# A change to a kernel

A Trainium2 kernel in raw Bass. Each change is traced through the code before it is run; then its result is given, and at the end why.

## The inputs

From the reference program:

~~~python
D_MODEL = 1024
BATCH = 1
SEQ = 2048
DEPTH = 1
PLE_DIM = 256
HG_HEADS = 8
HG_KEY = 128
HG_VAL = 128
HG_KWIDTH = HG_HEADS * HG_KEY
HG_WIDTH = HG_HEADS * HG_VAL
HG_CHUNK = 64
S5_GROUP = 16
S5_WIDTH = 512
S5_GROUPS = S5_WIDTH // S5_GROUP
S5_STATE = 64
DT_MIN = 0.001
DT_MAX = 0.1
NORM_EPS = 1e-6
IN_SIZES = (HG_KWIDTH, HG_KWIDTH, HG_WIDTH, HG_WIDTH, S5_WIDTH, S5_WIDTH, D_MODEL, D_MODEL)
IN_COLS = HG_KWIDTH * 2 + HG_WIDTH * 2 + S5_WIDTH * 2 + D_MODEL * 2
kernel_name = "hybrid_hgrn2_s5_gated_block"
_drawn_inputs = setup_inputs
def setup_inputs(seed: int = 0) -> dict:
    key = jax.random.key(seed)
    ks = jax.random.split(key, 24)
    n = lambda k, shape, scale: jax.random.normal(k, shape, jnp.float32) * scale
    L, G, N, C = DEPTH, S5_GROUPS, S5_STATE, S5_GROUP
    a_im_base = jnp.pi * jnp.arange(N, dtype=jnp.float32)
    return {
        "x": n(ks[0], (BATCH, SEQ, D_MODEL), 1.0),
        "p": n(ks[1], (DEPTH, BATCH, SEQ, PLE_DIM), 1.0),
        "norm_g": 1.0 + n(ks[2], (L, D_MODEL), 0.02),
        "w_in": n(ks[3], (L, D_MODEL, IN_COLS), D_MODEL ** -0.5),
        "hg_lb": n(ks[4], (DEPTH + 1, HG_KWIDTH), 0.1),
        "hg_norm_g": 1.0 + n(ks[5], (L, HG_WIDTH), 0.02),
        "w_o_hg": n(ks[6], (L, HG_WIDTH, D_MODEL), HG_WIDTH ** -0.5),
        "s5_a_re": -0.5 + n(ks[7], (L, G, N), 0.01),
        "s5_a_im": a_im_base[None, None, :] + n(ks[8], (L, G, N), 0.01),
        "s5_log_dt": jax.random.uniform(ks[9], (L, G), jnp.float32, math.log(DT_MIN), math.log(DT_MAX)),
        "s5_b_re": n(ks[10], (L, G, N, C), (2.0 * C) ** -0.5),
        "s5_b_im": n(ks[11], (L, G, N, C), (2.0 * C) ** -0.5),
        "s5_c_re": n(ks[12], (L, G, C, N), N ** -0.5),
        "s5_c_im": n(ks[13], (L, G, C, N), N ** -0.5),
        "s5_d": n(ks[14], (L, G, C), 1.0),
        "w_glu": n(ks[15], (L, S5_WIDTH, 2 * S5_WIDTH), S5_WIDTH ** -0.5),
        "b_glu": n(ks[16], (L, 2 * S5_WIDTH), 0.01),
        "w_o_s5": n(ks[17], (L, S5_WIDTH, D_MODEL), S5_WIDTH ** -0.5),
        "w_out": n(ks[18], (L, D_MODEL, D_MODEL), D_MODEL ** -0.5),
        "ple_norm_g": 1.0 + n(ks[19], (L, D_MODEL), 0.02),
        "w_ple": n(ks[20], (L, PLE_DIM, D_MODEL), PLE_DIM ** -0.5),
        "w_ple_gate": n(ks[21], (L, D_MODEL, D_MODEL), D_MODEL ** -0.5),
        "final_norm_g": 1.0 + n(ks[22], (D_MODEL,), 0.02),
    }
def setup_inputs(seed=0):
    import zlib
    import numpy as np
    out = dict(_drawn_inputs(seed))
    spreads = {}
    factors = {'norm_g': 4.389,
     'hg_norm_g': 60.724,
     's5_a_re': 64.0,
     's5_a_im': 52.616,
     's5_log_dt': 53.472,
     's5_b_re': 64.0,
     's5_b_im': 64.0,
     's5_c_re': 64.0,
     's5_c_im': 64.0,
     'b_glu': 168.24,
     'ple_norm_g': 200.0,
     'final_norm_g': 22.472,
     'p': 3.542,
     'w_ple': 3.544,
     'w_ple_gate': 5.042}
    for name, (base, spread) in spreads.items():
        noise = np.random.default_rng([zlib.crc32(name.encode()), seed]).standard_normal(out[name].shape)
        drawn = base * np.exp(spread * noise) if base else spread * noise
        out[name] = __import__('jax').numpy.asarray(drawn.astype(out[name].dtype))
    for name, factor in factors.items():
        out[name] = (out[name] * factor).astype(out[name].dtype)
    return out
~~~

## The kernel

This version passes the check below. Parts that the changes do not touch are left out, as marked.

~~~python
from contextlib import ExitStack
import concourse.bass as bass
from concourse import mybir
F32 = mybir.dt.float32
F32R = mybir.dt.float32r
U32 = mybir.dt.uint32
ALU = mybir.AluOpType
ACT = mybir.ActivationFunctionType
ds = bass.ds
P = 128
SEQ = 2048
D = 1024
KT = D // P
TT = 512
NT = SEQ // TT
HEADS = 8
CH = 64
NCH = TT // CH
NPAIR = TT // P
# ... lines 20 to 25 left out
GC = 16
NS = 64
SC = 8
NCK = SEQ // SC
# ... lines 30 to 43 left out
    def sb(self, name, shape, dt=F32):
        return self.stack.enter_context(self.nc.sbuf_tensor(f"{self.tag}_{name}", shape, dt))
    def ps(self, name, shape=(P, TT)):
        return self.stack.enter_context(self.nc.psum_tensor(f"{self.tag}_{name}", list(shape), F32))
    def sem(self, name):
        s = self.stack.enter_context(self.nc.semaphore(f"{self.tag}_{name}"))
        self.nums.append(s.num)
        return s
# ... lines 52 to 68 left out
    for half, src in enumerate(blocks):
# ... lines 70 to 74 left out
    for half in range(2):
        sp.wait_ge(c["prefetched"][half], 16 * number + 16)
        sp.sem_inc(raw_in[half], 16)
def phase_norm_in(nc, c, a, u_hi, u_lo):
    FIRST = 4
    with Bufs(nc, "n0") as m:
# ... lines 81 to 83 left out
        u = m.sb("u", [P, 4, TT])
        lb2 = m.sb("lb2", [P, 2, HEADS])
        lbm = m.sb("lbm", [P, HEADS])
        lbs = m.sb("lbs", [P, HEADS])
        ms = m.ps("ms", (P, NT, TT))
        first_in, x_in = [m.sem(f"first_in{i}") for i in range(FIRST)], [m.sem(f"x_in{i}") for i in range(1, NT)]
        small_in = m.sem("small_in")
        sq_done, ms_done, ln_done, rstd_done = (m.sem(n) for n in ("sq", "ms", "ln", "rstd"))
        u_done, hi_done, lo_done = (m.sem(n) for n in ("u", "hi", "lo"))
        ones_done, lb_done, lbe_done = m.sem("ones"), m.sem("lb"), m.sem("lbe")
        mk = m.sem("masks")
        block = m.block()
        @block.sync
        def _(sp):
            for i in range(FIRST):
                ks = slice(i * KT // FIRST, (i + 1) * KT // FIRST)
                sp.dma_start(xs[:, 0, ks], a["x"][:, ks, 0:TT]).then_inc(first_in[i], 16)
            for dst, src in ((c["norm_g"][:], a["norm_g"]), (c["ple_g"][:], a["ple_norm_g"]),
                             (c["fin_g"][:], a["final_norm_g"]), (c["hg_g"][:], a["hg_norm_g"]),
                             (c["b_glu"][:], a["b_glu"]), (lb2[:], a["hg_lb"])):
                sp.dma_start(dst, src).then_inc(small_in, 16)
            for t in range(1, NT):
                if t >= 3:
                    sp.wait_ge(u_done, KT * (t - 2))
                sp.dma_start(xs[:, t % 3], a["x"][:, :, t * TT:(t + 1) * TT]).then_inc(x_in[t - 1], 16)
            prefetch(sp, c, [a["w_in"][FB], a["w_in"][GB]])
        @block.gpsimd
        def _(pool):
            pool.memset(c["ones"][:], 1.0).then_inc(ones_done, 1)
            pool.memset(c["ident"][:], 0.0).then_inc(mk, 1)
            pool.memset(c["causal"][:], 1.0).then_inc(mk, 1)
            pool.memset(c["restart"][:], 1.0).then_inc(mk, 1)
            pool.wait_ge(mk, 3)
            pool.affine_select(out=c["ident"][:], in_=c["ident"][:], compare_op=ALU.not_equal, fill=1.0,
                               base=0, pattern=[[-1, P]], channel_multiplier=1).then_inc(mk, 1)
# ... lines 119 to 126 stand in the diff
            for n in range(NT * KT):
                t, k = n // KT, n % KT
                pe.wait_ge(sq_done, n + 1)
                pe.matmul(ms[:, t], c["ones"][:], sq[:, n % 2], start=k == 0, stop=k == KT - 1).then_inc(ms_done, 1)
        @block.scalar
        def _(act):
            def square(n):
                t, k = n // KT, n % KT
                if t == 0 and k % (KT // FIRST) == 0:
                    act.wait_ge(first_in[k // (KT // FIRST)], 16)
                elif k == 0:
                    act.wait_ge(x_in[t - 1], 16)
                if n >= 2:
                    act.wait_ge(ms_done, n - 1)
                act.activation(sq[:, n % 2], xs[:, t % 3, k], ACT.Square).then_inc(sq_done, 1)
            def one_over_rms(t):
                act.wait_ge(ms_done, KT * (t + 1))
                if t >= 2:
                    act.wait_ge(u_done, KT * (t - 1))
                act.activation(rstd[:, t % 2], ms[:, t], ACT.Ln, scale=1.0 / D, bias=c["eps"][:]).then_inc(ln_done, 1)
                act.wait_ge(ln_done, t + 1)
                act.activation(rstd[:, t % 2], rstd[:, t % 2], ACT.Exp, scale=-0.5).then_inc(rstd_done, 1)
            for k in range(KT):
                square(k)
            act.preload_act_table_set("natural_log_exp_and_others")
            act.wait_ge(lb_done, 1)
            one_over_rms(0)
            act.wait_ge(lb_done, 3)
            act.activation(lb2[:], lb2[:], ACT.Exp).then_inc(lbe_done, 1)
            for t in range(NT):
                for k in range(KT):
                    n = t * KT + k
                    act.wait_ge(u_done, n + 1)
                    act.activation(u_hi[:, k, t * TT:(t + 1) * TT], u[:, n % 4], ACT.Copy).then_inc(hi_done, 1)
                    if t + 1 < NT and k < KT // 2:
# ... lines 162 to 166 left out
        def _(dve):
            def split_lo(n):
                t, k = n // KT, n % KT
                dve.wait_ge(hi_done, n + 1)
                at = slice(t * TT, (t + 1) * TT)
                dve.tensor_tensor(u_lo[:, k, at], u[:, n % 4], u_hi[:, k, at].bitcast(F32), ALU.subtract).then_inc(lo_done, 1)
            dve.memset(c["eps"][:], EPS).then_inc(lb_done, 1)
            dve.wait_ge(small_in, 16 * 6)
            dve.tensor_tensor(lbm[:], lb2[:, 0], lb2[:, 1], ALU.max).then_inc(lb_done, 1)
            dve.wait_ge(lb_done, 2)
            dve.tensor_tensor(lb2[:], lb2[:], lbm[:].rearrange("p (a h) -> p a h", a=1).to_broadcast([P, 2, HEADS]),
                              ALU.subtract).then_inc(lb_done, 1)
            for t in range(NT):
                dve.wait_ge(rstd_done, t + 1)
                for k in range(KT):
                    n = t * KT + k
                    if n >= 4:
                        dve.wait_ge(lo_done, n - 3)
                    dve.scalar_tensor_tensor(u[:, n % 4], xs[:, t % 3, k], c["norm_g"][:, k:k + 1], rstd[:, t % 2],
                                             ALU.mult, ALU.mult).then_inc(u_done, 1)
                    if n >= 2:
                        split_lo(n - 2)
                if t == 0:
                    dve.wait_ge(lbe_done, 1)
                    dve.tensor_tensor(lbs[:], lb2[:, 0], lb2[:, 1], ALU.add).then_inc(lb_done, 1)
                    dve.wait_ge(lb_done, 4)
                    dve.reciprocal(lbs[:], lbs[:]).then_inc(lb_done, 1)
                    dve.wait_ge(lb_done, 5)
                    dve.tensor_tensor(c["lb"][:], lb2[:, 0], lbs[:], ALU.mult).then_inc(lb_done, 1)
                    dve.wait_ge(lb_done, 6)
                    dve.tensor_scalar(c["omlb"][:], c["lb"][:], -1.0, 1.0, ALU.mult, ALU.add).then_inc(lb_done, 1)
                    dve.tensor_scalar(c["nomlb"][:], c["lb"][:], 1.0, None, ALU.subtract).then_inc(lb_done, 1)
            split_lo(NT * KT - 2)
            split_lo(NT * KT - 1)
def phase_hgrn(nc, c, a, u_hi, u_lo):
    STEPS = HEADS * NT
    KIND = [FB, GB, IB, QB]
    with Bufs(nc, "hg") as m:
        raw = c["raw"]
        w_hi = m.sb("w_hi", [P, 4, KT, P], F32R)
        w_lo = m.sb("w_lo", [P, 4, KT, P], F32R)
# ... lines 208 to 215 stand in the diff
        ivn = m.sb("ivn", [P, NPAIR, P])
        sT = m.sb("sT", [P, NPAIR, P])
        osq = m.sb("osq", [P, TT])
# ... lines 219 to 225 stand in the diff
        pf, pg, pi, pq = (m.ps(n) for n in ("pf", "pg", "pi", "pq"))
        pk, pv, psc, po = (m.ps(n) for n in ("pk", "pv", "psc", "po"))
        raw_in = [m.sem(f"raw_in{i}") for i in range(2)]
        w_hi_done, w_lo_done, proj_done = m.sem("w_hi"), m.sem("w_lo"), m.sem("proj")
        turned, kv_done, o_done, ms_done = (m.sem(n) for n in ("turned", "kv", "o", "ms"))
        sigf, sigg, iv_done, lf_done = (m.sem(n) for n in ("sigf", "sigg", "ivc", "lfd"))
        coef_done, e2_done, e1_done = m.sem("coefd"), m.sem("e2"), m.sem("e1")
        ivn_done, osq_done, ln_done, rstd_done = (m.sem(n) for n in ("ivn", "osqd", "ln", "rstdd"))
# ... lines 234 to 240 stand in the diff
        def heads(engine, head):
            head(0, True, False)
            with engine.Fori(1, HEADS - 1) as h:
                head(h, False, False)
            head(HEADS - 1, False, True)
        @block.sync
        def _(sp):
            def head(h, first, last):
                for kind in range(2 if first else 0, 4):
                    sp.wait_ge(w_lo_done, h * 4 + kind - 1)
                    sp.dma_start(raw[:, kind % 2], a["w_in"][ds(h + KIND[kind], 1)].rearrange("a p k c -> (a p) k c")
                                 ).then_inc(raw_in[kind % 2], 16)
            prefetched(sp, c, 0, raw_in)
            heads(sp, head)
            sp.wait_ge(w_lo_done, HEADS * 4)
            prefetch(sp, c, [a["w_in"][UB], a["w_in"][UB + 1]])
            sp.wait_ge(y_done, STEPS)
            sp.dma_start(a["o_gated"][HEADS - 1, :, (NT - 1) * TT:], y[:]).then_inc(last_out, 16)
            sp.wait_ge(last_out, 16)
        @block.gpsimd
        def _(pool):
            def head(h, first, last):
                for t in range(NT - 1 if last else NT):
                    pool.wait_ge(y_done, h * NT + t + 1)
                    pool.dma_start(a["o_gated"][ds(h, 1), :, t * TT:(t + 1) * TT].rearrange("a p n -> (a p) n"),
                                   y[:]).then_inc(o_out, 16)
            pool.memset(sT[:], 0.0).then_inc(zeroed, 1)
            heads(pool, head)
            pool.wait_ge(o_out, 16 * STEPS - 16)
        @block.tensor
        def _(pe):
            def project(n, t, kind, new_weights):
                if new_weights:
                    pe.wait_ge(w_lo_done, n + kind + 1)
                out = (pf, pg, pi, pq)[kind]
                at = slice(t * TT, (t + 1) * TT)
                for k in range(KT):
                    ins = split_matmuls(pe, out[:], w_hi[:, kind, k], w_lo[:, kind, k], u_hi[:, k, at], u_lo[:, k, at],
# ... lines 279 to 319 stand in the diff
                pe.matmul(psc[:], ones_r[:], osq_lo[:], start=False, stop=True).then_inc(ms_done, 1)
            def head(h, first, last):
                for t in range(NT):
                    n = h * NT + t
                    recur = not (first and t == 0)
                    if recur:
                        pe.wait_ge(sigf, n)
                    project(n, t, 0, t == 0)
                    if recur:
                        turn(n - 1, first and t == 1)
                        pe.wait_ge(sg_done, n)
                    project(n, t, 1, t == 0)
                    if recur:
                        outer(n - 1)
                    project(n, t, 2, t == 0)
                    if recur:
                        attend(n - 1, first and t == 1)
                    project(n, t, 3, t == 0)
                    if recur:
                        mean_square(n - 1)
            heads(pe, head)
            turn(STEPS - 1, False)
            outer(STEPS - 1)
            attend(STEPS - 1, False)
            mean_square(STEPS - 1)
        @block.scalar
        def _(act):
            def round_weights(h, kind):
                act.wait_ge(raw_in[kind % 2], (h * 2 + kind // 2 + 1) * 16)
                act.activation(w_hi[:, kind], raw[:, kind % 2], ACT.Copy).then_inc(w_hi_done, 1)
            def turned_iv(s):
                act.wait_ge(turned, s * 3 * NPAIR + 2 * NPAIR)
                act.activation(ivn[:].rearrange("p a n -> p (a n)"), pv[:], ACT.Copy).then_inc(ivn_done, 1)
            def norm(s, first):
                act.wait_ge(o_done, (s + 1) * NPAIR)
                if not first:
                    act.wait_ge(yn_done, s)
                act.activation(osq[:], po[:], ACT.Square).then_inc(osq_done, 1)
# ... lines 358 to 360 left out
                act.activation(osq[:], psc[:], ACT.Ln, scale=1.0 / P, bias=c["eps"][:]).then_inc(ln_done, 1)
                act.wait_ge(ln_done, s + 1)
                act.activation(osq[:], osq[:], ACT.Exp, scale=-0.5).then_inc(rstd_done, 1)
            def head(h, first, last):
                for t in range(NT):
# ... lines 366 to 369 left out
                    if recur:
                        act.wait_ge(ke_done, n)
                    act.activation(sig[:], pf[:], ACT.Sigmoid).then_inc(sigf, 1)
                    if split:
                        round_weights(h + 1, 0)
                    if recur:
                        turned_iv(n - 1)
                    act.wait_ge(proj_done, n * 4 + 2)
                    if not first or t >= 2:
                        act.wait_ge(y_done, n - 1)
                    act.activation(sg[:, t % 2], pg[:], ACT.Sigmoid).then_inc(sigg, 1)
                    act.preload_act_table_set("natural_log_exp_and_others")
                    act.wait_ge(lfin_done, n + 1)
                    act.activation(lf[:], lf[:], ACT.Ln).then_inc(lf_done, 1)
                    if split:
                        round_weights(h + 1, 1)
                    act.wait_ge(arg_done, n + 1)
                    act.activation(coef[:], coef[:], ACT.Exp).then_inc(coef_done, 1)
                    act.wait_ge(d_done, n + 1)
                    act.activation(b[:], lf[:], ACT.Exp, scale=-1.0).then_inc(e2_done, 1)
                    act.activation(lf[:], lf[:], ACT.Exp).then_inc(e1_done, 1)
                    act.wait_ge(proj_done, n * 4 + 3)
                    act.activation(iv[:], pi[:], ACT.Copy).then_inc(iv_done, 1)
                    if split:
                        round_weights(h + 1, 2)
                    if recur:
                        norm(n - 1, first and t == 1)
                    if split:
                        act.wait_ge(proj_done, n * 4 + 4)
                        round_weights(h + 1, 3)
            act.activation(ones_r[:], c["ones"][:], ACT.Copy).then_inc(ones_done, 1)
            for kind in range(4):
                round_weights(0, kind)
            heads(act, head)
            turned_iv(STEPS - 1)
            norm(STEPS - 1, False)
        @block.vector
        def _(dve):
# ... lines 408 to 413 stand in the diff
                dve.tensor_tensor(w_lo[:, kind], raw[:, kind % 2], w_hi[:, kind].bitcast(F32),
                                  ALU.subtract).then_inc(w_lo_done, 1)
            def turned_scores(s):
                dve.wait_ge(turned, (s + 1) * 3 * NPAIR)
                dve.tensor_copy(ken[:].rearrange("p a n -> p (a n)"), pk[:]).then_inc(ken_done, 1)
                dve.copy_predicated(sT[:], c["causal"][:].rearrange("p (a n) -> p a n", a=1).to_broadcast([P, NPAIR, P]).bitcast(U32),
# ... lines 420 to 438 stand in the diff
            def gate(s, h, t):
                dve.wait_ge(rstd_done, s + 1)
                if not (isinstance(s, int) and s == 0):
                    dve.wait_ge(o_out, s * 16)
                dve.scalar_tensor_tensor(y[:], po[:], c["hg_g"][:, ds(h, 1)], osq[:], ALU.mult, ALU.mult).then_inc(yn_done, 1)
                dve.wait_ge(yn_done, s + 1)
                dve.tensor_tensor(y[:], y[:], sg[:, t % 2], ALU.mult).then_inc(y_done, 1)
            def head(h, first, last):
                for t in range(NT):
                    n = h * NT + t
                    recur = not (first and t == 0)
                    split = t == NT - 1 and not last
                    if recur:
                        dve.wait_ge(qe_done, n)
                    dve.wait_ge(sigf, n + 1)
                    dve.tensor_scalar(lf[:], sig[:], c["omlb"][:, ds(h, 1)], c["lb"][:, ds(h, 1)], ALU.mult,
                                      ALU.add).then_inc(lfin_done, 1)
                    if split:
                        split_weights(h + 1, 0)
                    if recur:
                        turned_scores(n - 1)
                        carry_state(n - 1, t == 1)
                    dve.wait_ge(sigg, n + 1)
                    dve.tensor_tensor(sg[:, t % 2], pg[:], sg[:, t % 2], ALU.mult).then_inc(sg_done, 1)
                    dve.wait_ge(lf_done, n + 1)
                    dve.tensor_tensor_scan(b[:], c["restart"][:], lf[:], 0.0, ALU.mult, ALU.add).then_inc(scan_done, 1)
                    if split:
                        split_weights(h + 1, 1)
                    dve.wait_ge(scan_done, n + 1)
                    dve.wait_ge(r_done, 2 * n + 1)
                    dve.tensor_tensor(col(R[:, 1:NCH + 1]), ends, mids, ALU.subtract).then_inc(r_done, 1)
                    dve.wait_ge(r_done, 2 * n + 2)
                    dve.tensor_tensor(col(coef[:]), col(R[:, 0:NCH]), mids, ALU.add).then_inc(arg_done, 1)
                    dve.tensor_tensor(chunks(lf), chunks(b), mids.to_broadcast([P, NCH, CH]), ALU.subtract).then_inc(d_done, 1)
# ... lines 473 to 490 stand in the diff
            dve.wait_ge(zeroed, 1)
            heads(dve, head)
            turned_scores(STEPS - 1)
            carry_state(STEPS - 1, False)
            split_square(STEPS - 1)
            gate(STEPS - 1, HEADS - 1, NT - 1)
def phase_s5(nc, c, a, u_hi, u_lo):
    NB, U_BLOCKS, Z_BLOCKS = 24, S5KT, 2 * S5KT
    NL = 2 * SC + 1
    NW = NCK // NT
    with Bufs(nc, "s5") as m:
        raw = c["raw"]
        w_hi = m.sb("w_hi", [P, 2, KT, P], F32R)
        w_lo = m.sb("w_lo", [P, 2, KT, P], F32R)
        stage = m.sb("stage", [P, NT, TT])
        are, aim, dt = m.sb("are", [P, PAIRS]), m.sb("aim", [P, PAIRS]), m.sb("dt", [P, PAIRS])
        bre, bim = m.sb("bre", [P, PAIRS, GC]), m.sb("bim", [P, PAIRS, GC])
        cre, cim = m.sb("cre", [P, PAIRS, GC]), m.sb("cim", [P, PAIRS, GC])
        dd = m.sb("dd", [GC, 2, PAIRS])
        kk = m.sb("kk", [P, NL])
        nn = m.sb("nn", [P, NCK])
        adt, turns = m.sb("adt", [P, PAIRS]), m.sb("turns", [P, PAIRS])
        mag, tn = m.sb("mag", [P, PAIRS, NL]), m.sb("tn", [P, PAIRS, NL])
        lr, li = m.sb("lr", [P, PAIRS, NL]), m.sb("li", [P, PAIRS, NL])
        den, nr = m.sb("den", [P, PAIRS]), m.sb("nr", [P, PAIRS])
        sr, si, st = m.sb("sr", [P, PAIRS]), m.sb("si", [P, PAIRS]), m.sb("st", [P, PAIRS])
        rho = m.sb("rho", [P, PAIRS])
        f_hi, f_lo = m.sb("f_hi", [P, PAIRS]), m.sb("f_lo", [P, PAIRS])
        bb = m.sb("bb", [P, 2, GC])
        X = m.sb("X", [P, 2, SC, GC])
        Z = m.sb("Z", [P, 2, SC + 1, GC])
        mt = m.sb("mt", [P, SC + 1, GC])
        w_in_t = m.sb("w_in_t", [P, 2, P])
        msb = m.sb("msb", [GC, 2, SC, GC])
# ... lines 525 to 532 left out
        py = [m.ps(f"py{q}") for q in range(2)]
# ... lines 534 to 537 left out
        sig_done, staged, stored = m.sem("sig"), m.sem("staged"), m.pool_dma_sem("stored")
# ... lines 539 to 541 left out
        xz_done, turned_done, msb_done, intra_in = m.sem("xz"), m.sem("turned"), m.sem("msb_d"), m.sem("intra_in")
# ... lines 543 to 558 left out
        def _(sp):
            def load_weights(b, r):
                sp.dma_start(raw[:, r], a["w_in"][ds(b + UB, 1)].rearrange("a p k c -> (a p) k c")).then_inc(raw_in[r], 16)
            def load_u(p, r):
                for q in range(2):
                    src = a["us"][ds(p * 2 + q, 1)].rearrange("a c j n -> (a j) c n")
                    sp.dma_start(U[:, r, q], src).then_inc(u_in[r], 16)
            def body(b, p, r, first, last):
# ... lines 567 to 579 left out
                for j in range(SC):
                    rows = slice(j * GC, (j + 1) * GC)
                    sp.dma_start(w_intra[rows, r, :, j * GC:P], msb[:, :, 0:SC - j].rearrange("c q j d -> c q (j d)")
                                 ).then_inc(intra_in, 16)
            prefetched(sp, c, 1, raw_in)
            for dst, src in ((are[:], a["s5_a_re"]), (aim[:], a["s5_a_im"]), (bre[:], a["s5_b_re"]), (bim[:], a["s5_b_im"]),
                             (cre[:], a["s5_c_re"]), (cim[:], a["s5_c_im"]), (dd[:], a["s5_d"]),
                             (dt[0:NS], a["s5_log_dt"][0:1].to_broadcast([NS, PAIRS])),
                             (dt[NS:P], a["s5_log_dt"][1:2].to_broadcast([NS, PAIRS]))):
# ... lines 589 to 597 left out
        def _(pool):
# ... lines 599 to 607 left out
            def store_y(p, r):
                pool.wait_ge(gelu_done, p + 1)
                for q in range(2):
                    dst = a["ys"][ds(p * 2 + q, 1)].rearrange("a c j n -> (a j) c n")
                    pool.dma_start(dst, ysb[:, r, q]).then_inc(ys_out[r], 16)
            def body(b, p, r, first, last):
                if p is not None and not first:
                    store_y(p - 1, 1 - r)
                for t in range(NT):
# ... lines 617 to 620 left out
                    else:
                        out = a["silu_z"][b - U_BLOCKS:b - U_BLOCKS + 1] if p is None else a["gates"][ds(p, 1)]
# ... lines 623 to 630 left out
        def _(pe):
            def project(b, r, t, first, ks=range(KT)):
                if not first and ks[0] == 0:
                    pe.wait_ge(staged, (b - 1) * NT + t + 1)
                at = slice(t * TT, (t + 1) * TT)
                for k in ks:
                    ins = split_matmuls(pe, ps[t][:], w_hi[:, r, k], w_lo[:, r, k], u_hi[:, k, at], u_lo[:, k, at],
                                        k == 0, k == KT - 1)
                if ks[-1] == KT - 1:
                    ins.then_inc(proj_done, 1)
            def body(b, p, r, first, last):
# ... lines 642 to 645 left out
                if p is not None:
# ... lines 647 to 649 left out
                    for q in range(2):
                        pe.transpose(px[:, q * P:(q + 1) * P], X[:, q].rearrange("p j c -> p (j c)"), c["ident"][:])
                    for q in range(2):
                        rows = slice(q * NS, (q + 1) * NS)
                        for k in range(2):
                            ins = pe.matmul(py[q][0:GC, NCK:NCK + P], bb[rows, k],
                                            Z[rows, k, 0:SC].rearrange("p j c -> p (j c)"), start=k == 0, stop=k == 1)
                    ins.then_inc(mats_done, 1)
                project(b, r, 1, head, range(3, KT))
                project(b, r, 2, head, range(0, 2))
                if p is not None:
# ... lines 661 to 664 left out
                    for k in range(2):
                        for q in range(2):
                            ins = pe.matmul(pin[q * NS:(q + 1) * NS, k * NCK:(k + 1) * NCK], w_in_t[:, k, q * NS:(q + 1) * NS],
                                            U[:, r, q], start=True, stop=True)
                    ins.then_inc(pin_done, 1)
                project(b, r, 2, head, range(2, KT))
                project(b, r, 3, head)
                if p is not None:
# ... lines 673 to 676 left out
                    for k in range(2):
                        for q in range(2):
                            rows = slice(q * NS, (q + 1) * NS)
                            ins = pe.matmul(py[q][:, 0:NCK], Z[rows, k, 1:SC + 1].rearrange("p j c -> p (j c)"),
                                            Hp[rows, k], start=False, stop=k == 1)
                    ins.then_inc(y_done, 1)
            slots(pe, body)
        @block.scalar
        def _(act):
            n_par = [0]
            def par(ins):
                n_par[0] += 1
                ins.then_inc(par_act, 1)
# ... lines 690 to 692 left out
            def gelu(p, r):
# ... lines 694 to 696 left out
                for q in range(2):
                    ins = act.activation(ysb[:, r, q], py[q][:, 0:NCK], ACT.Gelu_apprx_tanh)
                ins.then_inc(gelu_done, 1)
# ... lines 700 to 732 left out
        def _(dve):
            def split_weights(b, r):
                dve.wait_ge(w_hi_done, b + 1)
                dve.tensor_tensor(w_lo[:, r], raw[:, r], w_hi[:, r].bitcast(F32), ALU.subtract).then_inc(w_lo_done, 1)
            n_par = [0]
            def par(ins):
                n_par[0] += 1
                ins.then_inc(par_dve, 1)
                dve.wait_ge(par_dve, n_par[0])
            def parameters():
                bk = lambda x: x[:].rearrange("p (a b) -> p a b", b=1).to_broadcast([P, PAIRS, NL])
                bn = kk[:].rearrange("p (a b) -> p a b", a=1).to_broadcast([P, PAIRS, NL])
# ... lines 745 to 751 left out
                par(dve.tensor_scalar(li[:], tn[:], MAGIC, MAGIC, ALU.add, ALU.subtract))
                par(dve.tensor_tensor(tn[:], tn[:], li[:], ALU.subtract))
                par(dve.tensor_scalar(lr[:], tn[:], 0.25, None, ALU.add))
                par(dve.tensor_scalar(li[:], lr[:], MAGIC, MAGIC, ALU.add, ALU.subtract))
                dve.tensor_tensor(lr[:], lr[:], li[:], ALU.subtract).then_inc(chain, 1)
                dve.wait_ge(chain, 1)
                par(dve.tensor_copy(li[:], tn[:]))
                par(dve.tensor_scalar(f_hi[:], at(tn, SC), 192.0, 192.0, ALU.add, ALU.subtract))
                par(dve.tensor_tensor(f_lo[:], at(tn, SC), f_hi[:], ALU.subtract))
# ... lines 761 to 766 left out
                par(dve.tensor_tensor(den[:], den[:], st[:], ALU.add))
                par(dve.reciprocal(den[:], den[:]))
                par(dve.tensor_scalar(nr[:], at(lr, 1), 1.0, None, ALU.subtract))
                par(dve.tensor_tensor(sr[:], nr[:], are[:], ALU.mult))
                par(dve.tensor_tensor(st[:], at(li, 1), aim[:], ALU.mult))
                par(dve.tensor_tensor(sr[:], sr[:], st[:], ALU.add))
# ... lines 773 to 775 left out
                par(dve.tensor_tensor(si[:], si[:], st[:], ALU.subtract))
                par(dve.tensor_tensor(si[:], si[:], den[:], ALU.mult))
            LINKS = 38
            def pair(p, r, first):
                n = [0]
                def link(ins):
                    n[0] += 1
                    ins.then_inc(chain, 1)
                    dve.wait_ge(chain, p * LINKS + (n[0] + 1))
                pc = ds(p, 1)
                power = lambda x, j0, nj: x[:, pc, j0:j0 + nj].rearrange("p a j -> p j a").to_broadcast([P, nj, GC])
                chan = lambda x, nj: x.to_broadcast([P, nj, GC])
                sin, cos = trig[:, 0], trig[:, 1]
                def matrices():
# ... lines 790 to 793 left out
                    link(dve.scalar_tensor_tensor(bb[:, 0], flat(bre), sr[:, pc], mt[:, 0], ALU.mult, ALU.subtract))
                    link(dve.tensor_scalar(mt[:, 0], flat(bim), sr[:, pc], None, ALU.mult))
                    link(dve.scalar_tensor_tensor(bb[:, 1], flat(bre), si[:, pc], mt[:, 0], ALU.mult, ALU.add))
# ... lines 797 to 799 left out
                    link(dve.tensor_tensor(X[:, 0], X[:, 0], mt[:, 0:SC], ALU.subtract))
                    link(dve.tensor_tensor(X[:, 1], power(lr, rev, SC), chan(bb[:, 1:2], SC), ALU.mult))
                    link(dve.tensor_tensor(mt[:, 0:SC], power(li, rev, SC), chan(bb[:, 0:1], SC), ALU.mult))
                    link(dve.tensor_tensor(X[:, 1], X[:, 1], mt[:, 0:SC], ALU.add))
                    link(dve.tensor_tensor(Z[:, 0], power(lr, 0, SC + 1), chan(cre[:, pc], SC + 1), ALU.mult))
                    link(dve.tensor_tensor(mt[:], power(li, 0, SC + 1), chan(cim[:, pc], SC + 1), ALU.mult))
                    link(dve.tensor_tensor(Z[:, 0], Z[:, 0], mt[:], ALU.subtract))
                    link(dve.tensor_tensor(Z[:, 1], power(lr, 0, SC + 1), chan(cim[:, pc], SC + 1), ALU.mult))
                    link(dve.tensor_tensor(mt[:], power(li, 0, SC + 1), chan(cre[:, pc], SC + 1), ALU.mult))
                    link(dve.scalar_tensor_tensor(Z[:, 1].rearrange("p j c -> p (j c)"), Z[:, 1].rearrange("p j c -> p (j c)"),
                                                  -1.0, mt[:].rearrange("p j c -> p (j c)"), ALU.mult, ALU.subtract))
                    dve.sem_inc(xz_done, 1)
                def angles():
                    link(dve.tensor_scalar(t1[:], nn[:], f_hi[:, pc], None, ALU.mult))
                    link(dve.tensor_scalar(t2[:], t1[:], MAGIC, MAGIC, ALU.add, ALU.subtract))
                    link(dve.tensor_tensor(t1[:], t1[:], t2[:], ALU.subtract))
                    link(dve.scalar_tensor_tensor(t1[:], nn[:], f_lo[:, pc], t1[:], ALU.mult, ALU.add))
                    link(dve.tensor_scalar(t2[:], t1[:], MAGIC, MAGIC, ALU.add, ALU.subtract))
                    link(dve.tensor_tensor(sin, t1[:], t2[:], ALU.subtract))
                    link(dve.tensor_scalar(t1[:], sin, 0.25, None, ALU.add))
                    link(dve.tensor_scalar(t2[:], t1[:], MAGIC, MAGIC, ALU.add, ALU.subtract))
                    dve.tensor_tensor(cos, t1[:], t2[:], ALU.subtract).then_inc(ang_done, 1)
                def taps():
# ... lines 823 to 825 left out
                    for q in range(2):
                        src = py[q][0:GC, NCK:NCK + P]
                        dve.tensor_copy(msb[:, q, 1:SC].rearrange("c j d -> c (j d)"), src[:, GC:P])
                        dve.scalar_tensor_tensor(msb[:, q, 0], c["ident"][0:GC, 0:GC], dd[:, q, pc], src[:, 0:GC],
                                                 ALU.mult, ALU.add).then_inc(msb_done, 1)
                def states():
# ... lines 832 to 836 left out
                    link(dve.tensor_tensor(xt[:, 0], xt[:, 0], t1[:], ALU.add))
                    link(dve.tensor_tensor(xt[:, 1], im, cos, ALU.mult))
                    link(dve.tensor_tensor(t2[:], re, sin, ALU.mult))
                    link(dve.tensor_tensor(xt[:, 1], xt[:, 1], t2[:], ALU.subtract))
                    for k in range(2):
                        link(dve.tensor_tensor_scan(xt[:, k], rho[:, pc].to_broadcast([P, NCK]), xt[:, k], 0.0, ALU.mult, ALU.add))
# ... lines 843 to 845 left out
                    link(dve.tensor_tensor(Hp[:, 0, 1:], Hp[:, 0, 1:], t1[:, 0:last], ALU.subtract))
                    link(dve.tensor_tensor(Hp[:, 1, 1:], xt[:, 0, 0:last], sin[:, 0:last], ALU.mult))
                    link(dve.tensor_tensor(t2[:, 0:last], xt[:, 1, 0:last], cos[:, 0:last], ALU.mult))
                    link(dve.tensor_tensor(Hp[:, 1, 1:], Hp[:, 1, 1:], t2[:, 0:last], ALU.add))
                    assert n[0] == LINKS
                    dve.sem_inc(hp_done, 1)
                return matrices, angles, taps, states
            def body(b, p, r, first, last):
                if p is not None:
                    matrices, angles, taps, states = pair(p, r, first)
# ... lines 856 to 866 left out
                if p is not None:
                    taps()
                    states()
# ... lines 870 to 875 left out
        self.bank, self.use = bank, use
def phase_tail(nc, c, a):
# ... lines 878 to 887 left out
    with Bufs(nc, "t") as m:
# ... lines 889 to 916 left out
        r_set, r_hi_done, r_done = m.sem("r_set"), m.sem("r_hi"), m.sem("r_done")
# ... lines 918 to 944 left out
        def following(sec, body, t, i, by):
# ... lines 946 to 950 left out
            both = seq + nxt
            return both[at + by] if at + by < len(both) else None
# ... lines 953 to 971 left out
        def y_source(k, t):
            return a["ys"].rearrange("(k g) c j n -> k (g c) j n", k=S5KT)[k, :, :, ds(t * (TT // SC), TT // SC)]
        @block.sync
        def _(sp):
# ... lines 976 to 980 left out
            def load_ein(sec, i, t_data):
                src, js = {"glu": (a["silu_z"], [i]), "os5": (a["gates"][KT:2 * KT], [2 * i, 2 * i + 1]),
                           "ohg": (a["gates"][0:KT], [i])}.get(sec, (None, []))
                for j in js:
# ... lines 985 to 989 left out
                    sp.dma_start(ein[:, quarter], src[j, :, ds(t_data * TT, TT)]).then_inc(ein_in[quarter], 16)
# ... lines 991 to 1026 left out
        def _(pool):
            def load_xa(n, half, what, k, t):
# ... lines 1029 to 1032 left out
                elif what == "o":
                    src = a["o_gated"][k, :, ds(t * TT, TT)]
                else:
                    src = a["p"][:, k, ds(t * TT, TT)]
                pool.dma_start(xa[:, half], src).then_inc(xa_in[half], 16)
            def load_h(t):
                pool.dma_start(h[:], a["x"][:, :, ds(t * TT, TT)]).then_inc(h_in, 16)
            def store(t):
                for k in range(KT):
                    pool.wait_ge(fin_done, t * KT + k + 1)
                    pool.sem_inc(pool_waits, 1)
                    pool.dma_start(a["out"][k, :, ds(t * TT, TT)], h[:, k]).then_inc(stored, 16)
# ... lines 1045 to 1082 left out
        def _(pe):
# ... lines 1084 to 1088 left out
            def unit(sec, t, body, u, i, first, last):
                pe.wait_ge(w_lo_done, u + 1)
                kt, half = KTS[sec], parity(sec, body, t, i)
                def input_ready(k):
                    if sec == "ohg":
                        pe.wait_ge(x_lo_done, x_number(t - 1, not first, "o", k)[0] + 1)
                    elif sec == "out":
                        pe.wait_ge(r_done, r_index("ohg", t, body, k) + 1)
                    elif sec == "os5":
                        pe.wait_ge(r_done, r_index("glu", t, body, k) + 1)
# ... lines 1099 to 1103 left out
                for bl in range(KT // kt):
# ... lines 1105 to 1108 left out
                    for k in range(kt):
                        if i == 0 and bl == 0:
                            input_ready(k)
                        at = slice((bl * kt + k) * P, (bl * kt + k + 1) * P)
                        ins = split_matmuls(pe, ps[x.bank][:], w_hi[:, half, at], w_lo[:, half, at], hi[:, k], lo[:, k],
                                            k == 0, k == kt - 1)
                    ins.then_inc(filled[x.bank], 1)
# ... lines 1116 to 1122 left out
        def _(act):
# ... lines 1124 to 1154 left out
            def unit(sec, t, body, u, i, first, last):
                blocks = KT // KTS[sec]
                for bl in range(blocks):
# ... lines 1158 to 1180 left out
                    elif sec == "pgate":
                        act.wait_ge(filled[x.bank], x.use + 1)
                        n, half = r_index(sec, t, body, j), slot(sec, body, j, "r")
                        act.wait_ge(r_done, n - 1)
# ... lines 1185 to 1187 left out
                        act.wait_ge(r_done, n + 1)
# ... lines 1189 to 1208 left out
        def _(dve):
            def split_weights(number, half):
                dve.wait_ge(w_hi_done, number + 1)
                dve.tensor_tensor(w_lo[:, half], raw[:, half], w_hi[:, half].bitcast(F32), ALU.subtract).then_inc(w_lo_done, 1)
            def hi_number(sec, t, body, j):
                return j if not body else t * 12 + (4 + (0 if sec == "ohg" else 8) + j)
            def split_r(sec, t, body, j):
                half, buf = slot(sec, body, j, "r"), acts_z if sec == "glu" else acts_b
                dve.wait_ge(r_hi_done, hi_number(sec, t, body, j) + 1)
                dve.tensor_tensor(buf[1][:, j], r[:, half], buf[0][:, j].bitcast(F32), ALU.subtract).then_inc(r_done, 1)
            def add_square(number, start, sums):
# ... lines 1220 to 1224 left out
                else:
                    dve.wait_ge(summed, number)
                    dve.tensor_tensor(sumsq[:], sumsq[:], sq[:], ALU.add).then_inc(summed, 1)
# ... lines 1228 to 1234 left out
            def split_norm(t, k):
                dve.wait_ge(n_hi_done, t * KT + k + 1)
                dve.tensor_tensor(acts_a[1][:, k], xn[:, k % 2], acts_a[0][:, k].bitcast(F32), ALU.subtract).then_inc(n_lo_done, 1)
            def unit(sec, t, body, u, i, first, last):
# ... lines 1239 to 1247 left out
                for bl in range(blocks):
# ... lines 1249 to 1251 left out
                    if sec == "glu" and bl == 1:
                        n, half = r_index(sec, t, body, i), slot(sec, body, i, "r")
                        gate = tile(sec, t, j - 1, body)
                        if body or i >= 2:
                            dve.wait_ge(r_done, n - 1)
                        dve.wait_ge(drained[gate.bank], gate.use + 1)
                        dve.wait_ge(filled[x.bank], x.use + 1)
                        dve.scalar_tensor_tensor(r[:, half], p_, c["b_glu"][:, i:i + 1], sgb[:, i % 2], ALU.add, ALU.mult
# ... lines 1260 to 1270 left out
                    elif sec == "ohg":
                        n, half = r_index(sec, t, body, j), slot(sec, body, j, "r")
                        dve.wait_ge(r_done, n - 1)
# ... lines 1274 to 1277 left out
                        dve.tensor_tensor(r[:, half], r[:, half], mp[:, j], ALU.add).then_inc(r_set, 1)
                        while_rounded()
                        split_r(sec, t, body, j)
                    elif sec == "out":
# ... lines 1282 to 1284 left out
                        dve.tensor_tensor(h[:, j], p_, h[:, j], ALU.add).then_inc(drained[x.bank], 1)
                        add_square(t * 16 + j, j == 0, t * 2)
                    elif sec == "pgate":
# ... lines 1288 to 1291 left out
                        dve.tensor_tensor(h[:, j], h[:, j], r[:, half], ALU.add).then_inc(r_done, 1)
# ... lines 1293 to 1301 left out
            def split_x(t, body, what, k):
# ... lines 1303 to 1309 left out
                dve.tensor_tensor(lo, src, hi, ALU.subtract).then_inc(x_lo_done, 1)
# ... lines 1311 to 1322 left out
def build(nc, a):
    with ExitStack() as keep, Bufs(nc, "c") as m:
        Bufs.keep = keep
        c = dict(norm_g=m.sb("norm_g", [P, KT]), ple_g=m.sb("ple_g", [P, KT]), fin_g=m.sb("fin_g", [P, KT]),
                 hg_g=m.sb("hg_g", [P, HEADS]), b_glu=m.sb("b_glu", [P, KT]), lb=m.sb("lb", [P, HEADS]),
                 omlb=m.sb("omlb", [P, HEADS]), nomlb=m.sb("nomlb", [P, HEADS]), eps=m.sb("eps", [P, 1]),
                 ones=m.sb("ones", [P, P]), ident=m.sb("ident", [P, P]), causal=m.sb("causal", [P, P]),
# ... lines 1330 to 1356 left out
    half = glu.shape[0] // 2
# ... lines 1358 to 1378 left out
~~~

## The check

Each version is built for the chip and then run in the instruction-level simulator with its race detector on. The run must end, and the outputs must be finite and agree with the reference within bounds. A version can fail by a data race, a semaphore race, a deadlock, NaN or inf, wrong values, a read of memory that it has not written, or a refusal by the build. The simulator fills memory that was never written with NaN and refuses most reads of bytes that still belong to an earlier tile. The race detector takes semaphore waits and drains, with what follows from them, as order. Queue order serves between TensorE's matmuls and transposes, except in the row-tile case below; on another engine it does not order a compute instruction's write after an earlier compute instruction's read, whatever the distance. It also counts as data races, when nothing orders them, two engines on one PSUM bank and 32-partition quadrant, reads included; two matmuls from different row tiles of one tiling mode into one bank and quadrant; and two Pool instructions in which different Q7 cores both read or both write the same 16 partitions, the cores being counted from each operand's start partition. A wait on an engine's compute instruction covers its earlier compute instructions. Most reads of SBUF or PSUM bytes last written under another tensor's name are refused, padding included.

## Change 1, to the kernel above

~~~diff
--- before.py
+++ after.py
@@ -119,8 +119,6 @@
             pool.affine_select(out=c["causal"][:], in_=c["causal"][:], compare_op=ALU.is_ge, fill=0.0,
                                base=0, pattern=[[1, P]], channel_multiplier=-1).then_inc(mk, 1)
             pool.memset(c["restart"][:].rearrange("p (n j) -> p n j", j=CH)[:, :, 0:1], 0.0).then_inc(mk, 1)
-            pool.wait_ge(mk, 5)
-            pool.memset(c["causal"][0:CH, CH:P], 0.0).then_inc(mk, 1)
         @block.tensor
         def _(pe):
             pe.wait_ge(ones_done, 1)
@@ -208,8 +206,8 @@
         sig = m.sb("sig", [P, TT])
         lf = m.sb("lf", [P, TT])
         b = m.sb("b", [P, TT])
-        qe = m.sb("qe", [P, TT])
-        ke = m.sb("ke", [P, TT])
+        qe = m.sb("qe", [P, NPAIR, 3, CH])
+        ke = m.sb("ke", [P, NPAIR, 3, CH])
         iv = m.sb("iv", [P, TT])
         sg = m.sb("sg", [P, 2, TT])
         ken = m.sb("ken", [P, NPAIR, P])
@@ -219,7 +217,7 @@
         osq_hi, osq_lo = m.sb("osq_hi", [P, TT], F32R), m.sb("osq_lo", [P, TT], F32R)
         ones_r = m.sb("ones_r", [P, P], F32R)
         y = m.sb("y", [P, TT])
-        S = m.sb("S", [P, NCH, P])
+        S = m.sb("S", [P, NPAIR, P])
         G = m.sb("G", [P, P])
         R = m.sb("R", [P, NCH + 1])
         coef = m.sb("coef", [P, NCH])
@@ -234,7 +232,8 @@
         ken_done, masked, states, sg_done = (m.sem(n) for n in ("kend", "masked", "states", "sgd"))
         lfin_done, scan_done, arg_done, d_done = (m.sem(n) for n in ("lfin", "scan", "arg", "d"))
         ke_done, qe_done, yn_done, y_done = (m.sem(n) for n in ("ked", "qed", "yn", "yd"))
-        r_done, g_done = m.sem("r"), m.sem("g")
+        k_near_done, k_far_done, q_near_done, q_far_done = (m.sem(n) for n in ("knear", "kfar", "qnear", "qfar"))
+        r_done, g_done, psc_zeroed = m.sem("r"), m.sem("g"), m.sem("psc_zeroed")
         osq_hi_done, osq_lo_done, ones_done = m.sem("osq_hi_d"), m.sem("osq_lo_d"), m.sem("ones_d")
         zeroed, o_out, last_out = m.sem("zeroed"), m.pool_dma_sem("o_out"), m.sem("last_out")
         block = m.block()
@@ -279,41 +278,40 @@
                                         k == 0, k == KT - 1)
                 ins.then_inc(proj_done, 1)
             def turn(s, first):
-                pe.wait_ge(ke_done, s + 1)
+                pe.wait_ge(k_far_done, s + 1)
                 if not first:
-                    pe.wait_ge(g_done, s * NCH)
+                    pe.wait_ge(g_done, s * NPAIR)
                 for p in range(NPAIR):
                     at = slice(p * P, (p + 1) * P)
-                    pe.transpose(pk[:, at], ke[:, at], c["ident"][:]).then_inc(turned, 1)
+                    pe.transpose(pk[:, at], ke[:, p, 1:3].rearrange("p a j -> p (a j)"), c["ident"][:]).then_inc(turned, 1)
                 pe.wait_ge(iv_done, s + 1)
                 for p in range(NPAIR):
                     at = slice(p * P, (p + 1) * P)
                     pe.transpose(pv[:, at], iv[:, at], c["ident"][:]).then_inc(turned, 1)
-                pe.wait_ge(qe_done, s + 1)
+                pe.wait_ge(q_far_done, s + 1)
+                pe.wait_ge(psc_zeroed, 1)
                 if not first:
                     pe.wait_ge(ln_done, s)
                 for p in range(NPAIR):
-                    at = slice(p * P, (p + 1) * P)
-                    pe.matmul(psc[:, at], ke[:, at], qe[:, at], start=True, stop=True).then_inc(turned, 1)
+                    near, both = slice(p * P + CH, (p + 1) * P), slice(p * P, (p + 1) * P)
+                    pe.matmul(psc[0:CH, both], ke[:, p, 0], qe[:, p, 0:2].rearrange("p a j -> p (a j)"), start=True, stop=True)
+                    pe.matmul(psc[CH:P, near], ke[:, p, 2], qe[:, p, 2], start=True, stop=True).then_inc(turned, 1)
             def outer(s):
                 pe.wait_ge(ken_done, s + 1)
                 pe.wait_ge(ivn_done, s + 1)
-                for j in range(NCH):
-                    rows = slice(j % 2 * CH, j % 2 * CH + CH)
-                    out = (pk, pv)[j % 2][:, j // 2 * P:j // 2 * P + P]
-                    ins = pe.matmul(out, ken[rows, j // 2], ivn[rows, j // 2], start=True, stop=True)
+                for p in range(NPAIR):
+                    ins = pe.matmul(pk[:, p * P:(p + 1) * P], ken[:, p], ivn[:, p], start=True, stop=True)
                 ins.then_inc(kv_done, 1)
             def attend(s, first):
                 pe.wait_ge(masked, s + 1)
                 if not first:
                     pe.wait_ge(yn_done, s)
                 for p in range(NPAIR):
-                    for j in (2 * p, 2 * p + 1):
-                        pe.wait_ge(states, s * NCH + j + 1)
-                        at = slice(j * CH, (j + 1) * CH)
-                        pe.matmul(po[:, at], S[:, j], qe[:, at], start=j % 2 == 0, stop=False, skip_group_check=True)
-                    pe.matmul(po[:, p * P:(p + 1) * P], ivn[:, p], sT[:, p], start=False, stop=True,
-                              skip_group_check=True).then_inc(o_done, 1)
+                    pe.wait_ge(states, s * NPAIR + p + 1)
+                    at = slice(p * P, (p + 1) * P)
+                    pe.matmul(po[:, at], S[:, p], qe[:, p, 0:2].rearrange("p a j -> p (a j)"), start=True, stop=False,
+                              skip_group_check=True)
+                    pe.matmul(po[:, at], ivn[:, p], sT[:, p], start=False, stop=True, skip_group_check=True).then_inc(o_done, 1)
             def mean_square(s):
                 pe.wait_ge(osq_lo_done, s + 1)
                 pe.matmul(psc[:], ones_r[:], osq_hi[:], start=True, stop=False)
@@ -408,6 +406,8 @@
             mids = b[:].rearrange("p (n j) -> p n j", j=CH)[:, :, CH // 2 - 1:CH // 2]
             ends = b[:].rearrange("p (n j) -> p n j", j=CH)[:, :, CH - 1:CH]
             chunks = lambda x: x[:].rearrange("p (n j) -> p n j", j=CH)
+            half = lambda x, i: x[:].rearrange("p (a b j) -> p a b j", b=2, j=CH)[:, :, i]
+            second = coef[:].rearrange("p (a b) -> p a b", b=2)[:, :, 1:2].to_broadcast([P, NPAIR, CH])
             col = lambda x: x.rearrange("p (n a) -> p n a", a=1)
             def split_weights(h, kind):
                 dve.wait_ge(w_hi_done, h * 4 + kind + 1)
@@ -420,19 +420,16 @@
                                     psc[:].rearrange("p (a n) -> p a n", a=NPAIR)).then_inc(masked, 1)
             def carry_state(s, new_head):
                 dve.wait_ge(kv_done, s + 1)
-                for j in range(NCH):
-                    kv = (pk, pv)[j % 2][:, j // 2 * P:j // 2 * P + P]
-                    if new_head and j == 0:
+                for p in range(NPAIR):
+                    kv = pk[:, p * P:(p + 1) * P]
+                    if new_head and p == 0:
                         dve.memset(S[:, 0], 0.0).then_inc(states, 1)
-                        dve.wait_ge(states, s * NCH + 1)
                         dve.tensor_copy(G[:], kv).then_inc(g_done, 1)
                         continue
-                    if j == 0:
-                        dve.wait_ge(coef_done, s + 1)
-                    dve.wait_ge(g_done, s * NCH + j)
-                    dve.tensor_scalar(S[:, j], G[:], coef[:, j:j + 1], None, ALU.mult).then_inc(states, 1)
-                    dve.wait_ge(states, s * NCH + j + 1)
-                    dve.tensor_tensor(G[:], kv, S[:, j], ALU.add).then_inc(g_done, 1)
+                    dve.wait_ge(g_done, s * NPAIR + p)
+                    dve.tensor_scalar(S[:, p], G[:], coef[:, 2 * p:2 * p + 1], None, ALU.mult).then_inc(states, 1)
+                    dve.wait_ge(states, s * NPAIR + p + 1)
+                    dve.scalar_tensor_tensor(G[:], S[:, p], coef[:, 2 * p + 1:2 * p + 2], kv, ALU.mult, ALU.add).then_inc(g_done, 1)
             def split_square(s):
                 dve.wait_ge(osq_hi_done, s + 1)
                 dve.tensor_tensor(osq_lo[:], osq[:], osq_hi[:].bitcast(F32), ALU.subtract).then_inc(osq_lo_done, 1)
@@ -473,18 +470,28 @@
                     dve.wait_ge(arg_done, n + 1)
                     dve.tensor_copy(R[:, 0:1], R[:, NCH:NCH + 1]).then_inc(r_done, 1)
                     dve.wait_ge(e2_done, n + 1)
-                    dve.scalar_tensor_tensor(ke[:], sig[:], 1.0, b[:], ALU.subtract, ALU.mult).then_inc(ke_done, 1)
+                    dve.scalar_tensor_tensor(ke[:, :, 0], half(sig, 0), 1.0, half(b, 0), ALU.subtract, ALU.mult).then_inc(k_near_done, 1)
+                    dve.scalar_tensor_tensor(ke[:, :, 2], half(sig, 1), 1.0, half(b, 1), ALU.subtract, ALU.mult).then_inc(ke_done, 1)
+                    dve.wait_ge(k_near_done, n + 1)
+                    dve.wait_ge(coef_done, n + 1)
+                    dve.tensor_tensor(ke[:, :, 1], ke[:, :, 0], second, ALU.mult).then_inc(k_far_done, 1)
                     if split:
                         split_weights(h + 1, 2)
                     if recur:
                         split_square(n - 1)
                     dve.wait_ge(proj_done, n * 4 + 4)
                     dve.wait_ge(e1_done, n + 1)
-                    dve.scalar_tensor_tensor(qe[:], pq[:], c["nomlb"][:, ds(h, 1)], lf[:], ALU.mult, ALU.mult).then_inc(qe_done, 1)
+                    dve.scalar_tensor_tensor(qe[:, :, 2], half(pq, 1), c["nomlb"][:, ds(h, 1)], half(lf, 1), ALU.mult, ALU.mult
+                                             ).then_inc(q_near_done, 1)
+                    dve.scalar_tensor_tensor(qe[:, :, 0], half(pq, 0), c["nomlb"][:, ds(h, 1)], half(lf, 0), ALU.mult, ALU.mult
+                                             ).then_inc(qe_done, 1)
+                    dve.wait_ge(q_near_done, n + 1)
+                    dve.tensor_tensor(qe[:, :, 1], qe[:, :, 2], second, ALU.mult).then_inc(q_far_done, 1)
                     if recur:
                         gate(n - 1, h - 1 if t == 0 else h, (t - 1) % NT)
                     if split:
                         split_weights(h + 1, 3)
+            dve.memset(psc[:], 0.0).then_inc(psc_zeroed, 1)
             for kind in range(4):
                 split_weights(0, kind)
             dve.memset(R[:], 0.0).then_inc(r_done, 1)
~~~

### Trace

1. The hunks, in order.
- Hunk 1: drops the Pool wait `mk, 5` and the memset of `causal[0:CH, CH:P]`.
- Hunk 2: `qe` and `ke` become [128, 4, 3, 64].
- Hunk 3: `S` becomes [128, 4, 128].
- Hunk 4: adds `k_near_done`, `k_far_done`, `q_near_done`, `q_far_done`, `psc_zeroed`.
- Hunk 5: `turn` gets new waits, a new transpose source and two score matmuls per pair into `psc`; `outer` writes only `pk`; `attend` uses one state per pair.
- Hunk 6: adds the views `half` and `second` (of `coef`).
- Hunk 7: `carry_state` runs four trips and loses the `coef_done` wait and one `states` wait.
- Hunk 8: `ke` and `qe` get three writes each; a memset of `psc` is added.

2. Hunk 1. The only printed wait left on `mk` is `pool.wait_ge(mk, 3)`, met by the first three memsets. Lines 1330 to 1356 are left out, so no later use is judged. `causal` is now 1 for column ≥ partition over all 128 columns, which includes the far block.

3. Space. Per partition `qe` and `ke` each grow from 2048 to 3072 bytes, and `S` shrinks from 4096 to 2048. The net change is zero.

4. Values. Let M_j be the cumulative log-decay at the middle of chunk j. `R[:, 1:NCH + 1]` holds ends minus mids, so `coef[j]` = exp(R[j] + mids[j]) = exp(M_j − M_{j−1}). Keys carry exp(M_j − B) and queries exp(B − M_j). `ke[:, :, 1]` is slot 0 times `coef[2p+1]`, the first-half keys referred to M_{2p+1}. So `ke[:, p, 1:3]` is all referred to M_{2p+1}, as is the new `kv`. `qe[:, :, 1]` is slot 2 times `coef[2p+1]`, the second-half queries referred to M_{2p}. `S[p]` = G·`coef[2p]` is at M_{2p}, which suits `qe[:, p, 0:2]`. G = S·`coef[2p+1]` + kv is at M_{2p+1}. The algebra is consistent, and `coef` ≤ 1 adds no overflow.

5. Is the `coef` in `carry_state(n - 1)` the right one? It is read in trip n before `arg_done` of that trip, so it still holds trip n−1. The removed wait is replaced by `dve.wait_ge(coef_done, n + 1)` in the previous trip. The next write of `coef` follows waits on `scan_done` and `r_done`, whose instructions come later on VectorE than all these reads, the `second` read for `qe` included.

6. Score matmuls. `psc[0:CH, both]` has M = 64, N = 128; `psc[CH:P, near]` has M = 64, N = 64 and starts at partition 64. Both contract over 128 rows, so they share one row tile. The Trainium skill, "PSUM — Partial Sum Buffer", states that a first-matmul flag clears bits and not data, so earlier pairs survive. `psc[64:128, p*128 : p*128+64]` is not written by them, yet `copy_predicated` reads all of `psc`. For s = 0 the new memset supplies those bytes. Later `mean_square` does, and the mask discards them.

7. The memset of `psc`. It is VectorE's first instruction, an fp32 PSUM write, which is legal. `pe.wait_ge(psc_zeroed, 1)` orders the matmuls after it, and ScalarE reaches `psc` only after `mean_square`.

8. Counts. `turned` still rises by 12 per step, so the waits `s*12 + 8` and `(s+1)*12` hold. `g_done` and `states` rise by 4 per step. `turn(1)` waits for 4, `turn(31)` for 124, and `attend(31)` for 125 to 128, all reached.

9. Rewriting `ke`. In trip n the slot 0 and slot 2 writes must follow `turn(n - 1)` and the VectorE read of slot 0 in trip n−1. `turned_scores(n - 1)` waits `turned` ≥ 12n, which closes the first. The wait on `qe_done, n` at the top of the trip is on an instruction issued after the slot 1 write, which closes the second. `k_far_done` covers slots 0 and 2 for TensorE. `ke_done` still follows both reads of `sig` and `b`.

10. Rewriting `qe`. `attend(n - 1)` precedes `project(n, t, 3)` on TensorE, and VectorE waits `proj_done, n*4 + 4` before writing. The read of slot 2 in trip n−1 is covered by the `lfin_done`, `scan_done` chain of trip n. Both reads of `pq` and `lf` are covered by `qe_done`, which sits on the second of them. `project(n+1, t, 3)` follows `turn(n)`, which waited `q_far_done`.

11. `pk`. `outer` waits `ken_done`, so the copy out of `pk` is complete. `turn(s+1)` waits `g_done` ≥ 4(s+1), after the last `kv` read. `pv` is next written after `outer`, which waited `ivn_done`.

12. The removed `dve.wait_ge(states, s * NCH + 1)`. The new-head branch is now `dve.memset(S[:, 0], 0.0)` followed at once by `dve.tensor_copy(G[:], kv)`. These two touch different buffers. What else did the wait cover? It covered every earlier VectorE instruction, among them the last write of G.
- s = 0 (n = 1, t = 1): no earlier access to G is printed, so nothing conflicts.
- s = 4 (h = 1, t = 1, n = 5): the last access to G is `scalar_tensor_tensor(G[:], S[:, 3], ...)` in `carry_state(3)`, in trip n = 4. Later in trip 4 VectorE waits `scan_done, 5` and `r_done`, on instructions issued after it, and trip 5 opens with `qe_done, 5`. The write is ordered.
- The last read of G, the `tensor_scalar` for p = 3, is covered by its own `states` wait.

13. The memset of `S[:, 0]` at s = 4. Earlier readers are `attend(3)` on TensorE and the p = 0 update on VectorE. VectorE waited `proj_done, 4*4 + 4` in trip 4, which follows `attend(3)`. At p = 1 the wait `g_done, 17` is on the copy, covering the memset.

14. Ordinary trip, s = 1. p = 0 waits `g_done` ≥ 4, reads G, waits `states` ≥ 5, then writes G while reading `S[:, 0]`. The update has one PSUM tensor input (`kv`), one SBUF tensor and an fp32 pointer scalar, all from partition 0, which is legal.

15. `attend`. Each pair opens with `start=True` over 128 columns and closes with the accumulate before the next pair clears the bank's bits. The same skill page states that matmuls complete in program order, so each group is whole. `yn_done, s` still guards `po`.

16. Deadlock? `turn(n - 1)` in TensorE's trip n needs `k_far_done` and `q_far_done` ≥ n from VectorE's trip n−1. Those need `coef_done`, `e2_done`, `e1_done` and `proj_done` of trip n−1 only, and `coef_done` precedes `e2_done` on ScalarE. The tail `turn(31)` needs 32, reached in trip 31. No cycle forms.

17. Weighing. No step reached a fault. The riskiest new accesses are the unwritten quarter of `psc`, closed by the memset and `pe.wait_ge(psc_zeroed, 1)`, and the unguarded copy into G, closed by the `qe_done, n` wait. The forecast is a pass.

Verdict before the run: it passes the check (chance of passing: 85 in 100).

### Result

The version passed the check. It also gave the right result on a Trainium2 chip.

## Why change 1 passed

A near version failed with a data race:

~~~text
PsumBankConflict: PSUM bank conflict (core 0): DVE READ(hg_pk) and the earlier PE WRITE(hg_pk) both use PSUM bank 4, partitions 0-31, and nothing orders them: the earlier instruction is PE instruction #196 and engine DVE is only synchronized with PE instructions through #193.
Prior Instruction I-782 :  PE Matmult out=[dt.float32@hg_pk_set+384:[[512, 128], [1, 128]]] in=[dt.float32@hg_ivn_set+384:[[512, 128], [1, 128]], dt.float32@hg_ken_set+384:[[512, 128], [1, 128]]] start_tensor_calc=True stop_tensor_calc=True tile_size=(128, 128) tile_position=(0, 0)  update:S[hg_kv]++1
[cut]
~~~

From that version to this one:

~~~diff
--- before.py
+++ after.py
@@ -301,5 +301,6 @@
                 pe.wait_ge(ivn_done, s + 1)
                 for p in range(NPAIR):
-                    pe.matmul(pk[:, p * P:(p + 1) * P], ken[:, p], ivn[:, p], start=True, stop=True).then_inc(kv_done, 1)
+                    ins = pe.matmul(pk[:, p * P:(p + 1) * P], ken[:, p], ivn[:, p], start=True, stop=True)
+                ins.then_inc(kv_done, 1)
             def attend(s, first):
                 pe.wait_ge(masked, s + 1)
@@ -419,9 +420,9 @@
                                     psc[:].rearrange("p (a n) -> p a n", a=NPAIR)).then_inc(masked, 1)
             def carry_state(s, new_head):
+                dve.wait_ge(kv_done, s + 1)
                 for p in range(NPAIR):
                     kv = pk[:, p * P:(p + 1) * P]
                     if new_head and p == 0:
                         dve.memset(S[:, 0], 0.0).then_inc(states, 1)
-                        dve.wait_ge(kv_done, s * NPAIR + 1)
                         dve.tensor_copy(G[:], kv).then_inc(g_done, 1)
                         continue
@@ -429,5 +430,4 @@
                     dve.tensor_scalar(S[:, p], G[:], coef[:, 2 * p:2 * p + 1], None, ALU.mult).then_inc(states, 1)
                     dve.wait_ge(states, s * NPAIR + p + 1)
-                    dve.wait_ge(kv_done, s * NPAIR + p + 1)
                     dve.scalar_tensor_tensor(G[:], S[:, p], coef[:, 2 * p + 1:2 * p + 2], kv, ALU.mult, ALU.add).then_inc(g_done, 1)
             def split_square(s):
~~~

`outer` now writes all four `kv` blocks into `pk`, which is [128, 512] fp32, 2 KiB per partition: one PSUM bank. `carry_state` reads them from VectorE. The deciding rule is in the Trainium skill, "PSUM — Partial Sum Buffer": two engines on one bank and 32-partition quadrant collide even at different columns. The message applies the same rule.

Two lines, kept from the passing kernel, hold this: `ins.then_inc(kv_done, 1)` after the loop, on the last matmul only, and `dve.wait_ge(kv_done, s + 1)` at the top of `carry_state`. That page states that matmuls complete in program order, so the wait covers all four.

The near version incremented `kv_done` per matmul and waited `kv_done, s * NPAIR + 1` before `dve.tensor_copy(G[:], kv)`. VectorE could then read columns 0 to 127 while three matmuls still wrote the bank. The message matches: VectorE is synchronized through #193, and the conflicting write is #196, three later, at `hg_pk_set+384` = 3 × 128, the block of p = 3. The printed part does not name the read; it is likely that copy. The near version on a chip: not run.

The next writes of `pk`, in `turn`, are held by `pe.wait_ge(g_done, s * NPAIR)`.

The trace in hindsight. Steps 6, 7 and 12 closed real risks. Step 11 checked `pk` against `ken_done` and `g_done` but never tested the `kv_done` wait, where the near version broke.

Step 2, "met by the first three memsets": the first Pool memset raises `ones_done`; `mk` reaches 3 from the `ident`, `causal` and `restart` memsets.

Step 16, "of trip n−1 only": both increments also stand behind waits on `turned` and `kv_done` for step n−2, and `q_far_done` behind `osq_hi_done` in `split_square`.

Step 7's order for ScalarE's read of `psc` rested on left-out lines. The pass settles that, and step 2's open doubt about later waits on `mk`.

To carry over. When a change packs several matmul outputs into one PSUM bank that another engine reads, check that the reader waits for the last matmul into that bank, or that the matmuls it does not wait for are held behind the read, since separate columns of one bank and quadrant still collide.
